# A change to a kernel

A Trainium2 kernel in raw Bass. Each change is traced through the code before it is run; then its result is given, and at the end why.

## The inputs

From the reference program:

~~~python
D_MODEL = 1024
BATCH = 1
SEQ = 256
DEPTH = 2
GRID_W = 64
CTX_LEN = 256
N_HEADS = 8
Q_LORA = 256
KV_LORA = 128
QK_NOPE = 64
QK_ROPE = 32
V_HEAD = 64
ATT_WIDTH = N_HEADS * V_HEAD
ATT_SCALE = (QK_NOPE + QK_ROPE) ** -0.5
ROPE_BASE = 10000.0
Q_BLOCK = 128
FOURIER_WIDTH = 256
POOL_WINDOWS = (2, 4, 8, 16)
POOL_GROUP = 64
POOL_WIDTH = POOL_GROUP * len(POOL_WINDOWS)
N_BRANCH = 3
IN_WIDTH = Q_LORA + KV_LORA + QK_ROPE + FOURIER_WIDTH + POOL_WIDTH + N_BRANCH * D_MODEL
SPLITS = (Q_LORA, Q_LORA + KV_LORA, Q_LORA + KV_LORA + QK_ROPE,
          Q_LORA + KV_LORA + QK_ROPE + FOURIER_WIDTH,
          Q_LORA + KV_LORA + QK_ROPE + FOURIER_WIDTH + POOL_WIDTH)
PEER_HEADS = 8
N_KEYS = 128
N_EXPERTS = N_KEYS * N_KEYS
PEER_QDIM = 256
PEER_TOPK = 16
TOKEN_BLOCK = 128
EPS = 1e-6
DEPTH_2 = 1
HEAD_DIM = 64
ATT_WIDTH_2 = D_MODEL // 2
RWKV_WIDTH = D_MODEL - ATT_WIDTH_2
ATT_HEADS = ATT_WIDTH_2 // HEAD_DIM
RWKV_HEADS = RWKV_WIDTH // HEAD_DIM
AAA_LORA = 64
def setup_inputs(seed=0):
    out = dict(first_inputs(seed))
    for name, value in second_inputs(seed + 1).items():
        if name != "x":
            out[name + "_2"] = value
    return out
def setup_inputs(seed=0):
    import zlib
    import numpy as np
    out = dict(_drawn_inputs(seed))
    spreads = {}
    factors = {'ctx': 3.729,
     'b_mod': 3.685,
     'norm1_g': 5.989,
     'norm2_g': 4.273,
     'b_gate': 8.0,
     'q_norm_g': 8.0,
     'kv_norm_g': 8.0,
     'pool_scale': 7.913,
     'final_g': 2.793,
     'norm1_g_2': 4.937,
     'q_norm_g_2': 8.0,
     'k_norm_g_2': 8.0,
     'w_decay_up_2': 7.856,
     'k_k_2': 5.664,
     'k_a_2': 4.375,
     'lnx_g_2': 8.0,
     'lnx_b_2': 33.274,
     'norm2_g_2': 8.0,
     'peer_w_query_2': 3.573,
     'peer_sub_keys1_2': 3.729,
     'peer_sub_keys2_2': 3.695,
     'peer_u_2': 4.027,
     'peer_v_2': 3.595}
    for name, (base, spread) in spreads.items():
        noise = np.random.default_rng([zlib.crc32(name.encode()), seed]).standard_normal(out[name].shape)
        drawn = base * np.exp(spread * noise) if base else spread * noise
        out[name] = __import__('jax').numpy.asarray(drawn.astype(out[name].dtype))
    for name, factor in factors.items():
        out[name] = (out[name] * factor).astype(out[name].dtype)
    return out
~~~

## The kernel

This version passes the check below. Parts that the changes do not touch are left out, as marked.

~~~python
import math
import numpy as np
import concourse.bass as bass
import concourse.mybir as mybir
from contextlib import ExitStack
F32 = mybir.dt.float32
U32 = mybir.dt.uint32
I32 = mybir.dt.int32
ALU = mybir.AluOpType
ACT = mybir.ActivationFunctionType
AX = mybir.AxisListType.X
M, AD, SU = ALU.mult, ALU.add, ALU.subtract
D = 1024
NEG = -3.0e38
ATT_SCALE = 96 ** -0.5
# ... lines 16 to 61 left out
GROUP0 = ("zeros", "ident", "iota")
GROUP1 = ("cos", "sin", "pool", "rcos", "rsin")
GROUP2 = ("dist", "lcnt", "tri", "msk", "sel", "selT", "hblk")
WIDTH = {"zeros": 16, "ident": 128, "iota": 16, "cos": 512, "sin": 512, "pool": 2048, "rcos": 32, "rsin": 32,
# ... lines 66 to 72 stand in the diff
GK = 16
LAG = GK + 2
NEXT = 128
class Ring:
    def __init__(self, ids):
        self.ids, self.turn = ids, 0
# ... lines 79 to 83 left out
        self.i, self.n, self.at, self.ap = i, n, at, ap
class Mem:
    def __init__(self, arena, *ranges):
        self.arena, self.free = arena, [list(r) for r in ranges]
# ... lines 88 to 103 left out
class Walk:
    def __init__(self, e, K):
        self.e, self.K, self.S = e, K, K.S
        self.got, self.put, self.known, self.latest, self.before = {}, {}, {}, None, None
        self.uses = [0] * 8
        self.rings = {k: Ring(v) for k, v in RINGS.items()}
        self.ring = self.rings["wide"]
        self.slots = {k: Ring(v) for k, v in SLOTS.items()}
# ... lines 112 to 116 left out
    def wait_ge(self, sem, value):
        if value > self.known.get(sem.name, 0):
            self.e.wait_ge(sem, value)
            self.known[sem.name] = value
    def next(self, sem, n=1):
        self.got[sem.name] = self.got.get(sem.name, 0) + n
        return sem, self.got[sem.name]
    def inc(self, sem, n=1):
        self.put[sem.name] = self.put.get(sem.name, 0) + n
        self.before, self.latest = self.latest, (sem, self.put[sem.name])
        return sem, n
# ... lines 128 to 130 left out
        at = self.before if inc else self.latest
# ... lines 132 to 134 left out
        self.K.marks[name] = self.latest
    def bank(self, ring=None):
        ring = ring or self.ring
        i = ring.ids[ring.turn % len(ring.ids)]
        ring.turn += 1
        self.uses[i] += 1
        return Bank(i, self.uses[i], self.K.psum[:, 512 * i:512 * i + 512])
    def vacant(self, b):
        return self.S.free[b.i], b.n - 1
    def full(self, b):
        return self.S.full[b.i], b.n
    def drained(self, b):
        return self.S.free[b.i], b.n
    def fill(self, b):
        self.before, self.latest = self.latest, (self.S.full[b.i], b.n)
        return self.S.full[b.i], 1
    def drain(self, b):
        self.before, self.latest = self.latest, (self.S.free[b.i], b.n)
        return self.S.free[b.i], 1
# ... lines 154 to 163 left out
    def weave(self, front, back, rate, rings=("front", "back"), slots=(None, None), done=()):
        ring, slot = self.ring, self.slot
# ... lines 166 to 195 left out
        self.ring, self.slot = ring, slot
    def at(self, cost, stage):
        for n, said in enumerate(stage):
            self.cost = cost[n] if isinstance(cost, list) else cost
            yield said
    def run(self, stage):
        for _ in stage:
# ... lines 203 to 221 left out
    def units_of(self, n):
        for _ in range(n):
            yield
    def begin(self):
        pass
    def modvec(self, l, at, js):
        yield from self.units_of(len(js))
    def modhalf(self, at, vectors):
        yield from self.units_of(4 * len(vectors) + 2)
# ... lines 231 to 254 left out
    def qkvs(self, l, m, jobs):
        yield from self.latents(l, m, *jobs[0])
        for n, job in enumerate(jobs):
            yield from self.products(l, m, *job)
            if n + 1 < len(jobs):
# ... lines 260 to 266 stand in the diff
        yield from self.units_of(8 * (3 + len(srcs)))
    def gate_first(self, l, MX, ga, ty, AT):
        yield from self.units_of(8)
    def project(self, l, who, MX, ty):
# ... lines 271 to 328 left out
    def main(self):
        K, A, NB = self.K, self.K.A, self.K.NB
        GR, BG, BCR, GR2 = K.GR, K.BG, K.BCR, K.GR2
        area = lambda *ranges: Mem(K.arena, *ranges)
# ... lines 333 to 335 left out
        def temps(mem):
            return dict(qt=mem(768), kt=mem(768), kvt=mem(1024), junk=mem(256), rt=mem(3, 128), CQ=mem(2, 128), CK=mem(128))
        def peer_top(mem):
            m = dict(SV=mem(16, 16), SI=mem(16, 16, dt=U32), SF=mem(16, 16), tmp=mem(4, 128), CA=mem(8, 256),
                     TS=mem(8, 16), TP=mem(8, 16, dt=U32), TI=mem(2, 8, 16, dt=U32), ES=mem(2, 8, 16), s8=mem(8), s8b=mem(8))
# ... lines 341 to 347 stand in the diff
        QT, AFP = m0(8, 256), m0(8, 256)
        AT, FT, PL = AFP[:, 0:4, :], AFP[:, 4:6, :], AFP[:, 6:8, :]
        T0 = BG + 9216
        mx = area((GR2, BG))
        HTx, KTx, VVx = mx(8, 256), mx(8, 256), mx(2, 512)
        def query_costs(q, p, d, g):
            first, pick = 4 * [q] + [p] + 5 * [d], 13 * [g]
# ... lines 355 to 357 left out
        def mix_rest(l, who, HT, HP):
# ... lines 359 to 361 left out
            mem = area((T0, NB))
# ... lines 363 to 368 left out
        def start1():
            self.affine(K.arena[:, T0:T0 + 64], 0, HTx)
            self.affine(K.arena[:, T0:T0 + 64], 1, HTc)
            self.fence()
            for c0, n in ((0, 512), (512, 416)):
                yield from self.tok_major(0, c0, n, lambda i: K.H2[:, i, c0:c0 + n], (HTx, HTc))
            self.fence()
            self.small_weights(0)
            tm = temps(area((T0, NB)))
            yield from self.qkvs(0, tm, [(t, zrow(t), QT if t < 2 else None, (KTx, KTc)[t // 2], (VVx, VVc)[t // 2]) for t in range(4)])
            self.small_done()
            self.fence()
            yield from self.attend(4, att_bufs(area((T0, NB))), QT, [(KTx, VVx), (KTc, VVc)], AT)
            self.fence()
        pm = area((after_c, NB))
        QA, pt, HTp = pm(16, 256), peer_top(pm), pm(8, 256)
        def ctx_mix(queries):
            yield from queries
            yield from self.at(pick_costs(1.2, 0.7, 1.0), self.peer_topk(0, 1, pt, QA))
            self.fence()
            tm = temps(area((T0, NB)))
            self.small_weights(0)
# ... lines 391 to 397 stand in the diff
            yield from self.at(pick_costs(1.2, 0.8, 1.2), self.peer_topk(0, 3, pt, QA))
            self.fence()
        MX, ga = K.arena[:, T0:T0 + 2048].rearrange("p (k n) -> p k n", n=256), K.arena[:, T0 + 2048:T0 + 4096].rearrange("p (k n) -> p k n", n=256)
        L1E = T0 + 4096
        def x_mix():
# ... lines 403 to 417 left out
            mem = area((L1E, NB))
# ... lines 419 to 432 left out
        self.run(self.modvec(0, NB - 2048, [2]))
        self.run(cols(1))
        self.run(self.modvec(0, NB - 2048, [3]))
# ... lines 436 to 442 stand in the diff
        done = self.until(queries, (0, 0))
        self.weave(self.gather([0, 1, 2, 3], tables, gelu, [(0, 0, 5), (0, 0, 5), (0, 1, 5), (0, 1, 5)]),
                   ctx_then_x(queries), RATE0, done=done)
        self.folded(4)
        self.fence()
        self.slot, self.ring = self.slots["three"], self.rings["wide"]
        self.keys_in()
        def x_second():
            yield from self.modulate(1, A["norm1_g"][1], 0, 1, HTx)
            self.fence()
            yield from self.tok_major(1, 256, 160, lambda i: K.H2[:, 2 + i, 256:416], (HTx,))
            self.fence()
            self.small_weights(1)
            tm = temps(area((BG, BG + 2048), (L1E, NB)))
            yield from self.qkvs(1, tm, [(t, zrow(t), None, KTx, VVx) for t in (2, 3)])
            self.small_done()
            self.fence()
            yield from self.attend(4, att_bufs(area((BG, BG + 2048), (L1E, NB))), QT, [(KTc, VVc), (KTx, VVx)], AT)
            self.fence()
            yield from self.gate_first(1, MX, ga, area((L1E, NB))(256), AT)
# ... lines 463 to 469 stand in the diff
        self.run(self.modulate(1, A["norm2_g"][1], 3, 0, HTc))
        self.fence()
        self.slot, self.ring = self.slots["two"], self.rings["back"]
# ... lines 473 to 489 left out
        self.weave(self.gather([0, 1], tables, gelu, [(1, 0, 5), (1, 0, 5)]), queries_then_second(queries), RATE1, done=done)
        self.folded(6)
        self.fence()
        self.slot, self.ring = self.slots["three"], self.rings["wide"]
# ... lines 494 to 509 left out
        self.weave(recur_and_first(), self.attend2(), 2.0, rings=("step", "attend"))
        self.fence()
        self.run(self.first_state())
        for bt in range(4):
            self.weave(self.steps(bt % 2, bt), preps(bt + 1) if bt < 3 else iter(()), 2.25, rings=("step", "prep"))
        self.fence()
        self.ring = self.rings["most"]
        self.run(self.close())
        self.fence()
        self.ring = self.rings["wide"]
# ... lines 520 to 525 left out
        self.slot, self.ring = self.slots["two"], self.rings["back"]
# ... lines 527 to 536 left out
def heads(a, n=64):
    return a.rearrange("p (h n) -> p h n", n=n)
def eight(a):
    return a.unsqueeze(2).to_broadcast([128, 8, 64])
def twice(a):
    return heads(a).unsqueeze(2).to_broadcast([128, 8, 2, 64])
def units4(a):
    return a.rearrange("p (n i) -> p n i", i=128)
# ... lines 545 to 556 left out
class Vector(Walk):
    def tt(self, o, a, b, op, inc=None, free=False):
        if not free:
            self.follow(inc)
        self.e.tensor_tensor(o, a, b, op).then_inc(*(inc or self.inc(self.S.vec)))
    def ts(self, o, a, s1, s2, op0, op1, inc=None, free=False):
        if not free:
            self.follow(inc)
        if s2 is None:
            self.e.tensor_scalar(o, a, s1, None, op0).then_inc(*(inc or self.inc(self.S.vec)))
        else:
            self.e.tensor_scalar(o, a, s1, s2, op0, op1).then_inc(*(inc or self.inc(self.S.vec)))
    def stt(self, o, a, s, b, op0, op1, inc=None, free=False, accum=None):
# ... lines 570 to 572 left out
    def copy(self, o, a, inc=None):
        self.follow(inc)
        self.e.tensor_copy(o, a).then_inc(*(inc or self.inc(self.S.vec)))
    def red(self, o, a, op, inc=None):
        self.follow(inc)
        self.e.tensor_reduce(o, a, AX, op).then_inc(*(inc or self.inc(self.S.vec)))
    def recip(self, o, a, inc=None):
        self.follow(inc)
        self.e.reciprocal(o, a).then_inc(*(inc or self.inc(self.S.vec)))
    def memset(self, o, v, inc=None):
# ... lines 583 to 588 left out
        K, S = self.K, self.S
# ... lines 590 to 592 left out
        self.tt(K.svb, K.svb, K.cv, M, inc=self.inc(S.silu))
# ... lines 594 to 597 left out
        K, S = self.K, self.S
        rs = K.small[:, t:t + 1]
# ... lines 600 to 610 left out
        K = self.K
        c = cols[:, 0:32].rearrange("p (j i w) -> p j i w", i=4, w=2)
        scale = cols[:, 32 + 8 * who:40 + 8 * who]
# ... lines 614 to 617 left out
    def modvec(self, l, at, js):
        K, S = self.K, self.S
        m = 2 if l < 2 else 1
        for j in js:
            bias, md = K.arena[0:m, at + 512 * (j % 2):at + 512 * (j % 2) + 512], K.arena[0:m, at + 1024 + 512 * (j % 2):at + 1536 + 512 * (j % 2)]
            b = self.bank()
            self.wait_ge(*self.full(b))
            self.wait_ge(*self.next(S.bias_in[j % 2], 16))
            stored = self.got.get(S.mod_out[j % 2].name, 0)
            if stored:
                self.wait_ge(S.mod_out[j % 2], stored)
            self.got[S.mod_out[j % 2].name] = stored + 16
            self.tt(md, b.ap[0:m, :], bias, AD, inc=self.drain(b))
            self.mark(("bias", l, j))
            yield
    def modhalf(self, at, vectors):
        K, S = self.K, self.S
        bias, md = K.arena[0:1, at:at + 512], K.arena[0:1, at + 512:at + 1024]
# ... lines 636 to 643 left out
        last = None
        for n in range(len(vectors)):
# ... lines 646 to 649 left out
            last = b
# ... lines 651 to 659 left out
        S = self.S
# ... lines 661 to 665 left out
        K, S = self.K, self.S
# ... lines 667 to 682 left out
    def tok_major(self, l, c0, n, dst, HTs):
        self.load()
        for i in range(2 * len(HTs)):
            b = self.bank()
            if i % 2 == 0:
                self.wait_ge(*self.full(b))
                self.copy(dst(i), b.ap[:, 0:n], inc=self.drain(b))
# ... lines 690 to 693 left out
        K = self.K
# ... lines 695 to 703 left out
        self.tt(x2, r[2], r[0], AD, inc=turned and self.inc(turned))
    def latents(self, l, m, t, z, QT, KT, VV):
        K, S = self.K, self.S
        parts = ([(0, 256)] if QT is not None else []) + ([(256, 128)] if KT is not None else [])
        for c0, w in parts:
            zc, rs = z[:, c0:c0 + w], K.small[:, 8 + c0 // 256:9 + c0 // 256]
# ... lines 710 to 713 left out
    def products(self, l, m, t, z, QT, KT, VV):
        for on, dst, w in ((QT, m["qt"], 384), (KT, m["kvt"], 512)):
            if on is not None:
                for j in range(2):
                    b = self.bank()
                    self.wait_ge(*self.full(b))
                    self.copy(dst[:, w * j:w * j + w], b.ap[:, 0:w], inc=self.drain(b))
                yield
    def turns(self, l, m, t, z, QT, KT, VV):
        S, n = self.S, t % 2
# ... lines 724 to 730 left out
        if KT is not None:
# ... lines 732 to 737 left out
            self.copy(kt3[:, :, 64:96], kr.unsqueeze(1).to_broadcast([128, 8, 32]), inc=self.inc(S.k_ready))
            self.copy(VV[:, n, :].rearrange("p (h c) -> p h c", c=64), kv3[:, :, 64:128])
            for j in range(2):
                self.bank()
# ... lines 742 to 778 stand in the diff
        for f in range(2):
            for c in range(2):
                self.bank()
            yield
        for c in range(2):
            b = self.bank()
            self.wait_ge(*self.full(b))
            self.copy(FT[:, c, :], b.ap[:, 0:256], inc=self.drain(b))
# ... lines 787 to 790 left out
        for g in range(4):
            r = slice(64 * (g % 2), 64 * (g % 2) + 64)
            b = self.bank()
            self.wait_ge(*self.full(b))
            self.ts(PL[r, g // 2, :], b.ap[r, 0:256], K.cols2[r, l, 27 + g // 2:28 + g // 2], None, M, None, inc=self.drain(b))
        yield
    def gates(self, l, srcs, MX, gs, ty, HT):
        for j in range(8):
            self.load()
            first = True
            for i in range(3):
# ... lines 802 to 807 left out
                self.wait_ge(*self.full(b))
                if first:
                    self.tt(MX[:, j, :], gs[i], b.ap[:, 0:256], M, inc=self.drain(b))
                else:
                    self.tt(ty, gs[i], b.ap[:, 0:256], M, inc=self.drain(b))
                    self.tt(MX[:, j, :], MX[:, j, :], ty, AD)
                first = False
                yield
    def gate_first(self, l, MX, ga, ty, AT):
        self.load()
        for j in range(8):
            b = self.bank()
            self.wait_ge(*self.full(b))
            self.tt(ty, ga[:, j, :], b.ap[:, 0:256], M, inc=self.drain(b))
            self.tt(MX[:, j, :], MX[:, j, :], ty, AD)
            yield
    def project(self, l, who, MX, ty):
        n0, g, g_in = self.row()
        self.wait_ge(*g_in)
        for c in range(2):
            self.load()
            for i in range(2):
                b = self.bank()
                self.wait_ge(*self.full(b))
                self.tt(ty, b.ap, g[:, 512 * c:512 * c + 512], M, inc=self.drain(b))
# ... lines 833 to 845 left out
    def peer_first(self, t, m, blk):
        S = self.S
        b = self.bank()
        yield
        self.wait_ge(*self.full(b))
# ... lines 851 to 854 left out
    def top16(self, v, ix, src, tmp, b=None):
        e, S, n = self.e, self.S, len(v)
# ... lines 857 to 877 left out
        for j in range(n):
            self.wait_ge(*step[j])
            last = b is not None and j == n - 1
# ... lines 881 to 883 left out
        K, S = self.K, self.S
# ... lines 885 to 926 left out
        K, S = self.K, self.S
# ... lines 928 to 971 left out
        K, S = self.K, self.S
# ... lines 973 to 983 left out
        K, S = self.K, self.S
        self.held = (n0, self.gr, g_in), (n1, sc, sc_in), (n2, self.sh, sh_in) = self.row(), self.row(), self.row()
# ... lines 986 to 998 left out
        K, S = self.K, self.S
        x, h, rs = K.XR[:, t, :], K.H2[:, t, :], K.small[:, t:t + 1]
        self.norm_scale(rs, D)
        self.stt(x, x, rs, K.final_g, M, M, inc=self.inc(S.final_x))
# ... lines 1003 to 1005 left out
        self.tt(h, h, self.sh, AD, inc=self.inc(S.modulated))
# ... lines 1007 to 1020 left out
        K = self.K
# ... lines 1022 to 1035 left out
        K, S = self.K, self.S
        ss, mx, nm, rs = K.small[:, 0:8], K.small[:, 8:16], K.small[:, 16:24], K.small[:, 24:32]
# ... lines 1038 to 1053 left out
        inner, out = Ring(self.ring.ids[:-1]), Ring(self.ring.ids[-1:])
        def scores(t, h):
            b = self.bank(inner)
            bi = K.BI[:, h % 2, :]
            if h > 1 or t:
                self.wait_ge(S.prob2, 8 * t + h - 1)
            self.stt(bi, K.dist[:, t, :], 2.0 ** -(h + 1), K.lcnt[:, t, :], M, AD)
            yield
            self.wait_ge(*self.full(b))
            self.stt(bi, b.ap[:, 0:256], 0.125, bi, M, AD, inc=self.drain(b))
            self.red(mx[:, h:h + 1], bi, ALU.max)
            self.ts(nm[:, h:h + 1], mx[:, h:h + 1], -1.0, None, M, None, inc=self.inc(S.row_max))
            yield
            yield
        def values(t, h):
            self.bank(inner)
            yield
            yield
            yield
# ... lines 1073 to 1085 left out
        K, S = self.K, self.S
# ... lines 1087 to 1139 left out
        K, S = self.K, self.S
# ... lines 1141 to 1151 left out
        self.tt(Q, K.ident.unsqueeze(1).to_broadcast([128, 4, 128]), Mt, SU, inc=self.inc(S.inverse0))
# ... lines 1153 to 1179 left out
        self.tt(Q, Q, units4(b.ap), SU, inc=self.drain(b))
# ... lines 1181 to 1184 left out
        self.memset(self.K.ST, 0.0, inc=self.inc(self.S.state))
        yield
    def steps(self, bf, bt):
        K, S = self.K, self.S
# ... lines 1189 to 1205 left out
        K, S = self.K, self.S
# ... lines 1207 to 1226 left out
class Tensor(Walk):
    zs, rows_of, latent_of = {}, {}, {}
    def mm(self, o, l, r, start, stop):
        return self.e.matmul(o, l, r, start=start, stop=stop)
    def turn4(self, b, src, fill=True):
        n = len(src)
        for i, (o, x) in enumerate(src):
            ins = self.e.transpose(o, x, self.K.ident)
            if i == n - 1 and fill:
                ins.then_inc(*self.fill(b))
# ... lines 1237 to 1242 left out
    def modvec(self, l, at, js):
        K = self.K
        m, c0 = (2, 0) if l < 2 else (1, 2)
        for j in js:
            s = self.load()
            w = s.ap.rearrange("p (k n) -> p k n", n=512)
            b = self.bank()
            self.wait_ge(*s.at)
            self.wait_ge(*self.vacant(b))
            for k in range(8):
                i = self.mm(b.ap[0:m, :], K.svb[:, k, c0:c0 + m], w[:, k, :], k == 0, k == 7)
            i.then_inc(*self.fill(b))
            self.rows_of[j] = b
            self.mark(("w", s.i, s.n))
            yield
    def modhalf(self, at, vectors):
        K, S = self.K, self.S
# ... lines 1260 to 1277 left out
        K, S = self.K, self.S
# ... lines 1279 to 1284 left out
    def modcols(self, at, cols, j):
        K = self.K
# ... lines 1287 to 1290 left out
        for i in range(4):
            ins = self.mm(b.ap[:, 2 * i:2 * i + 2], md[:, 128 * i:128 * i + 128], K.ident[0:2, 0:2], True, True)
# ... lines 1293 to 1295 left out
        K, S = self.K, self.S
# ... lines 1297 to 1307 left out
    def tok_major(self, l, c0, n, dst, HTs):
# ... lines 1309 to 1311 left out
        for i in range(2 * len(HTs)):
            HT = HTs[i // 2]
            b = self.bank()
            self.wait_ge(*self.vacant(b))
            for k in range(8):
                ins = self.mm(b.ap[:, 0:n], HT[:, k, 128 * (i % 2):128 * (i % 2) + 128], w[:, k, 0:n], k == 0, k == 7)
            ins.then_inc(*self.fill(b))
# ... lines 1319 to 1330 left out
        S = self.S
        parts = ([(0, 2)] if QT is not None else []) + ([(256, 1)] if KT is not None else [])
        for c0, nk in parts:
# ... lines 1334 to 1339 left out
    def products(self, l, m, t, z, QT, KT, VV):
        sq = self.sq
        if QT is not None:
            self.wait_ge(*self.drained(self.latent_of[0]))
            for j in range(2):
# ... lines 1345 to 1348 left out
                i.then_inc(*self.fill(bj))
            self.queries_in = bj
            yield
        if KT is not None:
            self.wait_ge(*self.drained(self.latent_of[256]))
            for j in range(2):
                bj = self.bank()
                self.wait_ge(*self.vacant(bj))
                self.mm(bj.ap, m["CK"], sq.ukv[:, 512 * j:512 * j + 512], True, True).then_inc(*self.fill(bj))
            yield
    def turns(self, l, m, t, z, QT, KT, VV):
        S = self.S
# ... lines 1361 to 1371 left out
        if KT is not None:
            kt3 = m["kt"].rearrange("p (h c) -> p h c", c=96)
            self.wait_ge(*self.next(S.k_ready))
            for j in range(2):
                bj = self.bank()
                self.wait_ge(*self.vacant(bj))
# ... lines 1378 to 1422 stand in the diff
        turned = []
        for f, km in enumerate((K.kcos, K.ksin)):
            for c in range(2):
# ... lines 1426 to 1429 left out
                i.then_inc(*self.fill(b))
# ... lines 1431 to 1434 left out
        for c in range(2):
# ... lines 1436 to 1442 left out
            i.then_inc(*self.fill(b))
            yield
        pooled = []
        for g in range(4):
# ... lines 1447 to 1450 left out
            i.then_inc(*self.fill(b))
            pooled.append(b)
            yield
        for g in range(4):
# ... lines 1455 to 1458 left out
            self.mm(b.ap[r, 0:256], sq.grp[:, g, :], pz[:, g, :], True, True).then_inc(*self.fill(b))
        self.small_done()
        yield
    def gates(self, l, srcs, MX, gs, ty, HT):
        for j in range(8):
            s = self.load()
            self.wait_ge(*s.at)
            for i in range(3):
# ... lines 1467 to 1469 left out
                for k in range(8):
                    ins = self.mm(b.ap[:, 0:256], wg[:, k, :], HT[:, k, :], k == 0, k == 7)
                ins.then_inc(*self.fill(b))
# ... lines 1473 to 1477 left out
                nk = BRANCH[i][1]
                o = (3584, 3072, 3328)[i]
                wy = s.ap[:, o:o + 128 * nk].rearrange("p (k n) -> p k n", n=128)
                for k in range(nk):
                    ins = self.mm(b.ap[:, 0:256], wy[:, k, :], srcs[i][:, k, :], k == 0, k == nk - 1)
                ins.then_inc(*self.fill(b))
# ... lines 1484 to 1486 left out
    def gate_first(self, l, MX, ga, ty, AT):
# ... lines 1488 to 1490 left out
        for j in range(8):
# ... lines 1492 to 1495 left out
            i.then_inc(*self.fill(b))
# ... lines 1497 to 1499 left out
    def project(self, l, who, MX, ty):
        self.row()
        for c in range(2):
# ... lines 1503 to 1505 left out
            for i in range(2):
                b = self.bank()
                self.wait_ge(*self.vacant(b))
                for k in range(8):
                    ins = self.mm(b.ap, MX[:, k, 128 * i:128 * i + 128], w[:, k, :], k == 0, k == 7)
# ... lines 1511 to 1515 left out
        S = self.S
# ... lines 1517 to 1534 left out
        K = self.K
# ... lines 1536 to 1544 left out
        for _ in range(5):
# ... lines 1546 to 1548 left out
        for _ in range(ha, hb, 4):
            for _ in range(5):
                yield
        for _ in range(6):
# ... lines 1553 to 1559 left out
        K, S = self.K, self.S
# ... lines 1561 to 1583 left out
        for _ in range(3):
            self.row()
    def second_norm(self, t):
        K, S = self.K, self.S
# ... lines 1588 to 1597 left out
        K = self.K
# ... lines 1599 to 1614 left out
        K = self.K
# ... lines 1616 to 1632 left out
        K, S = self.K, self.S
# ... lines 1634 to 1642 left out
        inner, out = Ring(self.ring.ids[:-1]), Ring(self.ring.ids[-1:])
        def scores(t, h):
            b = self.bank(inner)
            self.wait_ge(*self.vacant(b))
            self.mm(b.ap[:, 0:256], K.QT2[0:64, h, 128 * t:128 * t + 128], K.KT2[0:64, h, :], True, True).then_inc(*self.fill(b))
            yield
            yield
            yield
        def values(t, h, ab):
            b = self.bank(inner)
            self.wait_ge(S.prob2, 8 * t + h + 1)
            self.wait_ge(*self.vacant(b))
            self.turn4(b, [(b.ap[:, 128 * i:128 * i + 128], K.PB2[h % 2][:, 128 * i:128 * i + 128]) for i in range(2)])
            yield
            yield
            self.wait_ge(*self.drained(b))
            for i in range(2):
                ins = self.mm(ab.ap[:, 64 * h:64 * h + 64], K.PT2[h % 2][:, 128 * i:128 * i + 128], K.Z2[:, i, 1024 + 64 * h:1088 + 64 * h], i == 0, i == 1)
            if h == 7:
                ins.then_inc(*self.fill(ab))
            yield
# ... lines 1664 to 1673 left out
        K, S = self.K, self.S
# ... lines 1675 to 1713 left out
        K, S = self.K, self.S
# ... lines 1715 to 1778 left out
        prod(K.AR, Q, rows=pr)
# ... lines 1780 to 1786 left out
        K, S = self.K, self.S
# ... lines 1788 to 1829 left out
        K, S = self.K, self.S
# ... lines 1831 to 1841 left out
        K, S = self.K, self.S
# ... lines 1843 to 1849 left out
class Scalar(Walk):
    def act(self, o, i, f, inc=None, scale=1.0, bias=0.0, accum=None, free=False):
        if not free:
            self.follow(inc)
        self.e.activation(o, i, f, bias=bias, scale=scale, accum_out=accum).then_inc(*(inc or self.inc(self.S.act)))
    def evict(self, b, o, i, scale=1.0):
        self.wait_ge(*self.full(b))
        self.act(o, i, ACT.Copy, scale=scale, inc=self.drain(b))
    def fence(self):
        K, S = self.K, self.S
        self.act(K.token_s, K.token_s2, ACT.Copy, inc=self.inc(S.fence_scalar))
# ... lines 1861 to 1875 left out
        K, S = self.K, self.S
# ... lines 1877 to 1883 left out
        self.act(K.svb, K.cv, ACT.Sigmoid, inc=self.inc(S.silu_sig))
        self.wait_ge(*self.next(S.x_in, 16 * 5))
    def tables(self):
        K, S = self.K, self.S
# ... lines 1888 to 1892 left out
        K, S = self.K, self.S
# ... lines 1894 to 1901 left out
    def modvec(self, l, at, js):
        K, S = self.K, self.S
        m = 2 if l < 2 else 1
        for j in js:
            md = K.arena[0:m, at + 1024 + 512 * (j % 2):at + 1536 + 512 * (j % 2)]
            b = self.bank()
            self.wait_ge(*self.drained(b))
            latest = self.latest
            self.e.dma_start(K.modd[2 * l:2 * l + m, 512 * j:512 * j + 512], md).then_inc(*self.inc(S.mod_out[j % 2], 16))
            self.latest = latest
            yield
    def modhalf(self, at, vectors):
        K, S = self.K, self.S
# ... lines 1915 to 1920 left out
        last = None
        for n in range(len(vectors)):
# ... lines 1923 to 1927 left out
            last = b
# ... lines 1929 to 1934 left out
        S = self.S
        self.act(junk, x, ACT.Square, accum=o, inc=self.inc(S.norm_squares))
        self.wait_ge(*self.next(S.norm_mean))
        self.act(o, o, ACT.Sqrt, inc=self.inc(S.norm_root))
# ... lines 1939 to 1944 left out
        K, S = self.K, self.S
# ... lines 1946 to 1963 left out
    def latents(self, l, m, t, z, QT, KT, VV):
        K = self.K
        parts = ([(0, 256, 24, 2)] if QT is not None else []) + ([(256, 128, 26, 1)] if KT is not None else [])
        for c0, w, col, nk in parts:
            self.norm_scale(z[:, c0:c0 + w], K.small[:, 8 + c0 // 256:9 + c0 // 256], m["junk"][:, 0:w])
            b = self.bank()
            self.wait_ge(*self.full(b))
            for k in range(nk):
                o = m["CQ"][:, k, :] if nk == 2 else m["CK"]
                self.act(o, b.ap[:, 128 * k:128 * k + 128], ACT.Copy, scale=K.cols2[:, l, col + k:col + k + 1],
                         inc=self.drain(b) if k == nk - 1 else None)
# ... lines 1975 to 1981 left out
    def turns(self, l, m, t, z, QT, KT, VV):
        n = t % 2
        for dst in (QT, KT):
            if dst is not None:
                for j in range(2):
                    b = self.bank()
                    self.evict(b, dst[0:96, 4 * j:4 * j + 4, 128 * n:128 * n + 128], b.ap[0:96, :].rearrange("p (i n) -> p i n", n=128))
# ... lines 1989 to 2020 stand in the diff
            for c in range(2):
                b = self.bank()
                self.evict(b, cz[:, f, c, :], b.ap[:, 0:256], scale=1.0 if f == 0 else -1.0)
# ... lines 2024 to 2034 left out
    def gates(self, l, srcs, MX, gs, ty, HT):
        K = self.K
        used = [None] * 3
        for j in range(8):
            self.load()
            for i in range(3):
                b = self.bank()
                self.wait_ge(*self.full(b))
# ... lines 2043 to 2045 left out
                self.act(g_, b.ap[:, 0:256], ACT.Sigmoid, bias=K.cols2[:, l, 8 * i + j:8 * i + j + 1], inc=self.drain(b))
# ... lines 2047 to 2078 left out
        for _ in range(6):
            yield
    def peer_pick(self, t, ha, hb):
        K, S = self.K, self.S
        for _ in range(1 + 5 * len(range(ha, hb, 4)) + 6):
            yield
        gt = K.GT[:, t, 16 * ha:16 * hb].rearrange("p (h k) -> p h k", k=16)
        self.wait_ge(*self.next(S.gate_shift))
        self.act(gt, gt, ACT.Exp, inc=self.inc(S.gate_exp))
# ... lines 2088 to 2093 left out
        K, S = self.K, self.S
# ... lines 2095 to 2124 left out
        K, S = self.K, self.S
# ... lines 2126 to 2131 left out
    def second_norm(self, t):
        K, S = self.K, self.S
        x, h, rs = K.XR[:, t, :], K.H2[:, t, :], K.small[:, t:t + 1]
# ... lines 2135 to 2151 left out
        for _ in range(4):
# ... lines 2153 to 2155 left out
        K, S = self.K, self.S
        ss, nm, rs = K.small[:, 0:8], K.small[:, 16:24], K.small[:, 24:32]
# ... lines 2158 to 2166 left out
        def scores(t, h):
            self.bank(inner)
            yield
            yield
            self.wait_ge(*self.next(S.row_max))
            self.act(K.PB2[h % 2], K.BI[:, h % 2, :], ACT.Exp, bias=nm[:, h:h + 1], accum=rs[:, h:h + 1], inc=self.inc(S.prob2))
            yield
        def values(t, h):
            b = self.bank(inner)
            yield
            self.evict(b, K.PT2[h % 2], b.ap[:, 0:256])
            yield
            yield
# ... lines 2180 to 2288 left out
class Pool(Walk):
    def modhalf(self, at, vectors):
        K, A, S = self.K, self.K.A, self.S
        self.settled()
        for n, (l, j) in enumerate(vectors):
            cs = slice(512 * j, 512 * j + 512)
            rows = (A["w_mod"][l] if l < 2 else A["ada_w_2"][0])[:, cs].rearrange("(p k) n -> p k n", k=8)
            biases = A["b_mod"][l:l + 1, :] if l < 2 else A["ada_b_2"][0:1, :]
            for half in range(2):
                self.halves_in += 1
                if self.halves_in > 2:
                    self.wait_ge(*K.marks["sums", self.halves_in - 2])
                self.e.dma_start(K.wbuf[2][:, 2048 * half:2048 * half + 2048].rearrange("p (k n) -> p k n", n=512),
                                 rows[:, 4 * half:4 * half + 4, :]).then_inc(S.sums_in[half], 16)
            if n:
                self.wait_ge(*K.marks["sum bias", n - 1])
            self.e.dma_start(K.arena[0:1, at:at + 512], biases[0, cs].partition_broadcast(1)).then_inc(S.sum_bias, 16)
            yield from self.units_of(4)
        yield from self.units_of(2)
# ... lines 2308 to 2335 left out
class Sync(Walk):
# ... lines 2337 to 2348 left out
    def modvec(self, l, at, js):
        K, A, S = self.K, self.K.A, self.S
        m = 2 if l < 2 else 1
        src = A["w_mod"][l] if l < 2 else A["ada_w_2"][0]
        biases = A["b_mod"][l:l + 1, :] if l < 2 else A["ada_b_2"][0:1, :]
        if l:
            self.settled()
        for j in js:
            cs = slice(512 * j, 512 * j + 512)
            if j > 1:
                self.wait_ge(*K.marks["bias", l, j - 2])
            self.e.dma_start(K.arena[0:m, at + 512 * (j % 2):at + 512 * (j % 2) + 512],
                             biases[0, cs].partition_broadcast(m)).then_inc(S.bias_in[j % 2], 16)
            self.fetch(self.load(), lambda a: a.rearrange("p (k n) -> p k n", n=512), src[:, cs].rearrange("(p k) n -> p k n", k=8))
            yield
# ... lines 2364 to 2366 left out
    def small_weights(self, l):
        A = self.K.A
# ... lines 2369 to 2391 left out
    def second_consts(self):
        K, A, S = self.K, self.K.A, self.S
# ... lines 2394 to 2398 left out
    def second_mu(self):
        K, A, S = self.K, self.K.A, self.S
# ... lines 2401 to 2414 left out
    def second_rows(self):
        K, A, S = self.K, self.K.A, self.S
# ... lines 2417 to 2434 left out
def memory(nc, ctx, K):
    K.NB = NB = 53200
    K.arena = arena = ctx.enter_context(nc.sbuf_tensor("arena", [128, NB], F32))
# ... lines 2438 to 2502 left out
    ab = GR + 4096
# ... lines 2504 to 2525 left out
def semaphores(nc, ctx):
    S = Sems()
    one = lambda name: ctx.enter_context(nc.semaphore(name))
# ... lines 2529 to 2532 left out
    S.const_in, S.silu_sig, S.silu, S.x_in = one("const_in"), one("silu_sig"), one("silu"), one("x_in")
    S.sums_in, S.sum_bias, S.half_read = several("sums_in", 2), one("sum_bias"), one("half_read")
    S.bias_in, S.mod_out = several("bias_in", 2), several("mod_out", 2)
# ... lines 2536 to 2542 stand in the diff
    S.sum_read, S.tile_done, S.keys_in = one("sum_read"), one("tile_done"), one("keys_in")
    S.full, S.free = several("full", 8), several("free", 8)
    S.mu_in, S.second_in, S.rows_in, S.final_in, S.final_x = one("mu_in"), one("second_in"), one("rows_in"), one("final_in"), one("final_x")
# ... lines 2546 to 2551 left out
def program(nc, A, out, dbg):
    with ExitStack() as ctx:
# ... lines 2554 to 2559 left out
        def _(eng):
            Vector(eng, K).main()
        @block.tensor
        def _(eng):
            Tensor(eng, K).main()
        @block.scalar
        def _(eng):
            Scalar(eng, K).main()
        @block.gpsimd
        def _(eng):
            Pool(eng, K).main()
        @block.sync
        def _(eng):
# ... lines 2573 to 2602 left out
def build(nc, arrays, debug=None):
    A = {k: nc.dram_tensor("in_" + k, a.shape, mybir.dt.from_np(a.dtype), kind="ExternalInput").ap()
# ... lines 2605 to 2618 left out
~~~

## The check

Each version is built for the chip and then run in the instruction-level simulator with its race detector on. The run must end, and the outputs must be finite and agree with the reference within bounds. A version can fail by a data race, a semaphore race, a deadlock, NaN or inf, wrong values, a read of memory that it has not written, or a refusal by the build. The simulator fills memory that was never written with NaN and refuses most reads of bytes that still belong to an earlier tile.

## Change 1, to the kernel above

~~~diff
--- before.py
+++ after.py
@@ -66,7 +66,7 @@
          "dist": 512, "lcnt": 512, "tri": 512, "msk": 1024, "sel": 512, "selT": 512, "hblk": 8}
 RINGS = {"wide": [0, 1, 2, 3, 4, 5, 6, 7], "front": [0, 1, 2, 3], "back": [4, 5, 6, 7],
          "attend": [3, 4, 5, 6], "prep": [3, 4, 5], "step": [0, 1, 2],
-         "most": [0, 1, 2, 3, 4, 5], "few": [6, 7]}
+         "most": [0, 1, 2, 3, 4, 5], "five": [0, 1, 2, 3, 4], "few": [6, 7], "last": [5, 6, 7]}
 SLOTS = {"three": [0, 1, 2], "two": [0, 1], "third": [2]}
 BRANCH = (("w_oa", 4), ("w_ob", 2), ("w_oc", 2))
 ND = NU = 4
@@ -260,7 +260,10 @@
                 yield from self.latents(l, m, *jobs[n + 1])
             yield from self.turns(l, m, *job)
     def attend(self, nk, bufs, QT, kvs, AT):
-        yield from self.units_of(82)
+        yield from self.units_of(38)
+    def attend_rings(self):
+        ids = self.ring.ids
+        return Ring(ids[:2]), Ring(ids[2:-1]), Ring(ids[-1:])
     def spread(self, l, PL, FT, z, cz, pz):
         yield from self.units_of(9)
     def gates(self, l, srcs, MX, gs, ty, HT):
@@ -341,7 +344,7 @@
             m["TF"] = m["tmp"][:, 0:2, :].rearrange("p s (h k) -> p s h k", k=16)
             return m
         def att_bufs(mem):
-            return [mem(512) for _ in range(2)], [mem(512) for _ in range(2)], mem(512)
+            return [mem(4, 256) for _ in range(2)], [mem(512) for _ in range(3)]
         m0 = area((BG, NB))
         HTc, KTc, VVc = m0(8, 256), m0(8, 256), m0(2, 512)
         after_c = BG + 5120
@@ -391,7 +394,7 @@
             yield from self.at(1.4, self.qkvs(0, tm, [(t, zrow(t), QT, None, None) for t in (2, 3)]))
             self.small_done()
             self.fence()
-            yield from self.at(0.45, self.attend(2, att_bufs(area((T0, NB))), QT, [(KTc, VVc)], AT))
+            yield from self.at(0.97, self.attend(2, att_bufs(area((T0, NB))), QT, [(KTc, VVc)], AT))
             self.fence()
             yield from mix_rest(0, 1, HTc, HTc)
             yield from self.at(query_costs(2.8, 1.0, 0.8, 0.6), self.peer_q(0, 2, pt, HTc, QA))
@@ -436,7 +439,7 @@
         self.run(cols(2))
         self.run(cols(3))
         self.tables_there()
-        self.weave(start1(), self.modvec(0, NB - 2048, range(4, 12)), 0.13, slots=("two", "third"))
+        self.weave(start1(), self.modvec(0, NB - 2048, range(4, 12)), 0.2, rings=("five", "last"), slots=("two", "third"))
         self.run(mix_rest(0, 0, HTx, HTp))
         self.slot, self.ring = self.slots["two"], self.rings["back"]
         queries = self.at(query_costs(3.2, 1.2, 0.7, 0.5), self.peer_q(0, 0, pt, HTp, QA))
@@ -463,7 +466,7 @@
             self.fence()
             yield from self.project(1, 0, MX, area((L1E, NB))(512))
         vectors = [(2, j) for j in range(12)]
-        self.weave(x_second(), self.modhalf(K.H2R, vectors), 0.55, rings=("most", "few"), slots=("two", "third"))
+        self.weave(x_second(), self.modhalf(K.H2R, vectors), 0.85, rings=("most", "few"), slots=("two", "third"))
         self.fence()
         pm = area((BG + 2048, NB))
         QA, pt = pm(16, 256), peer_top(pm)
@@ -742,37 +745,37 @@
             yield
     def attend(self, nk, bufs, QT, kvs, AT):
         K, S = self.K, self.S
-        rs, nm, mx = K.small[:, 16:24], K.small[:, 24:32], K.small[:, 32:40]
-        PB, PT, at = bufs
-        inner, out = Ring(self.ring.ids[:-1]), Ring(self.ring.ids[-1:])
-        def scores(t, h):
-            b = self.bank(inner)
-            yield
+        rs, nm, mx = K.small[:, 16:32], K.small[:, 32:36], K.small[:, 36:40]
+        PT, PB = bufs
+        first, second, out = self.attend_rings()
+        for s in range(19):
+            if s < 16:
+                b, k = self.bank(first), s % 4
+                self.wait_ge(*self.full(b))
+                self.red(mx[:, k:k + 1], b.ap[:, 0:128 * nk], ALU.max)
+                self.ts(nm[:, k:k + 1], mx[:, k:k + 1], -ATT_SCALE, None, M, None, inc=self.inc(S.row_max))
+                yield
+            if s % 4 == 2 and s > 2:
+                if s % 8 == 6:
+                    ab = self.bank(out)
+                yield
+            if 2 <= s < 18:
+                bt = self.bank(second)
+                if s % 2 == 0:
+                    self.wait_ge(*self.full(bt))
+                    self.copy(PT[(s - 2) // 2 % 2][:, 0:nk, 0:128], bt.ap[:, 0:128 * nk].rearrange("p (i n) -> p i n", n=128), inc=self.drain(bt))
+                yield
+        self.wait_ge(*self.drained(b))
+        self.wait_ge(*self.full(bt))
+        self.recip(rs, rs)
+        for t in range(2):
+            self.copy(heads(PB[t]), eight(rs[:, 8 * t:8 * t + 8]), inc=self.inc(S.shares))
+        self.wait_ge(*self.drained(ab))
+        for t in range(2):
+            b = self.bank(first)
             self.wait_ge(*self.full(b))
-            self.red(mx[:, h:h + 1], b.ap[:, 0:128 * nk], ALU.max)
-            self.ts(nm[:, h:h + 1], mx[:, h:h + 1], -ATT_SCALE, None, M, None, inc=self.inc(S.row_max))
-            yield
-            yield
-            return b
-        def values(t, h):
-            b = self.bank(inner)
-            yield
-            if h % 2 == 0:
-                self.wait_ge(*self.full(b))
-                self.copy(PT[h % 2][:, 0:128 * nk], b.ap[:, 0:128 * nk], inc=self.drain(b))
-            yield
-        for t in range(2):
-            ab = self.bank(out)
-            for h in range(9):
-                if h < 8:
-                    bs = yield from scores(t, h)
-                if h > 0:
-                    yield from values(t, h - 1)
-            self.wait_ge(*self.full(ab))
-            self.wait_ge(*self.drained(bs))
-            self.recip(rs, rs)
-            self.tt(heads(at), heads(ab.ap), eight(rs), M, inc=self.drain(ab))
-            b = self.bank(inner)
+            at = AT[:, :, 128 * t:128 * t + 128]
+            self.tt(at, at, units4(b.ap), M, inc=self.drain(b))
             yield
     def spread(self, l, PL, FT, z, cz, pz):
         K = self.K
@@ -1378,45 +1381,45 @@
                 self.turn4(bj, [(bj.ap[0:96, 128 * i:128 * i + 128], kt3[:, 4 * j + i, :]) for i in range(4)])
             yield
     def attend(self, nk, bufs, QT, kvs, AT):
-        PB, PT, at = bufs
-        inner, out = Ring(self.ring.ids[:-1]), Ring(self.ring.ids[-1:])
-        def scores(t, h):
-            b = self.bank(inner)
+        PT, PB = bufs
+        first, second, out = self.attend_rings()
+        made = {}
+        for s in range(19):
+            if s < 16:
+                h, t = s // 2, s % 2
+                b = made[s] = self.bank(first)
+                self.wait_ge(*self.vacant(b))
+                for i, (KT, _) in enumerate(kvs):
+                    ins = self.mm(b.ap[:, 256 * i:256 * i + 256], QT[0:96, h, 128 * t:128 * t + 128], KT[0:96, h, :], True, True)
+                ins.then_inc(*self.fill(b))
+                yield
+            if s % 4 == 2 and s > 2:
+                p = (s - 6) // 4
+                if p % 2 == 0:
+                    ab = self.bank(out)
+                    self.wait_ge(*self.vacant(ab))
+                self.wait_ge(*self.drained(was))
+                self.wait_ge(*self.drained(bt))
+                for i in range(nk):
+                    for e in range(2):
+                        h = 2 * p + e
+                        ins = self.mm(ab.ap[64 * e:64 * e + 64, 256 * (p % 2):256 * (p % 2) + 256], kvs[i // 2][1][:, i % 2, 64 * h:64 * h + 64],
+                                      PT[e][:, i, :], i == 0, i == nk - 1)
+                if p % 2 == 1:
+                    ins.then_inc(*self.fill(ab))
+                yield
+            if 2 <= s < 18:
+                was = bt if s > 2 else None
+                bt = self.bank(second)
+                self.wait_ge(*self.drained(made[s - 2]))
+                self.wait_ge(*self.vacant(bt))
+                self.turn4(bt, [(bt.ap[:, 128 * i:128 * i + 128], PB[(s - 2) % 3][:, 128 * i:128 * i + 128]) for i in range(nk)])
+                yield
+        for t in range(2):
+            b = self.bank(first)
+            self.wait_ge(*self.next(self.S.shares))
             self.wait_ge(*self.vacant(b))
-            for i, (KT, _) in enumerate(kvs):
-                ins = self.mm(b.ap[:, 256 * i:256 * i + 256], QT[0:96, h, 128 * t:128 * t + 128], KT[0:96, h, :], True, True)
-            ins.then_inc(*self.fill(b))
-            yield
-            yield
-            yield
-            return b
-        def values(t, h, bs, ab):
-            b = self.bank(inner)
-            self.wait_ge(*self.drained(bs))
-            self.wait_ge(*self.vacant(b))
-            self.turn4(b, [(b.ap[:, 128 * i:128 * i + 128], PB[h % 2][:, 128 * i:128 * i + 128]) for i in range(nk)])
-            yield
-            yield
-            self.wait_ge(*self.drained(b))
-            for i in range(nk):
-                VV = kvs[i // 2][1]
-                ins = self.mm(ab.ap[:, 64 * h:64 * h + 64], PT[h % 2][:, 128 * i:128 * i + 128], VV[:, i % 2, 64 * h:64 * h + 64], i == 0, i == nk - 1)
-            if h == 7:
-                ins.then_inc(*self.fill(ab))
-        for t in range(2):
-            ab = self.bank(out)
-            self.wait_ge(*self.vacant(ab))
-            was = None
-            for h in range(9):
-                if h < 8:
-                    bs = yield from scores(t, h)
-                if h > 0:
-                    yield from values(t, h - 1, was, ab)
-                was = bs
-            self.wait_ge(*self.drained(ab))
-            b = self.bank(inner)
-            self.wait_ge(*self.vacant(b))
-            self.turn4(b, [(b.ap[:, 128 * i:128 * i + 128], at[:, 128 * i:128 * i + 128]) for i in range(4)])
+            self.turn4(b, [(b.ap[:, 128 * i:128 * i + 128], PB[t][:, 128 * i:128 * i + 128]) for i in range(4)])
             yield
     def spread(self, l, PL, FT, z, cz, pz):
         K, sq = self.K, self.sq
@@ -1989,32 +1992,34 @@
                 yield
     def attend(self, nk, bufs, QT, kvs, AT):
         K, S = self.K, self.S
-        rs, nm = K.small[:, 16:24], K.small[:, 24:32]
-        PB, PT, at = bufs
-        inner, out = Ring(self.ring.ids[:-1]), Ring(self.ring.ids[-1:])
-        def scores(t, h):
-            b = self.bank(inner)
-            yield
-            yield
-            self.wait_ge(*self.next(S.row_max))
-            self.act(PB[h % 2][:, 0:128 * nk], b.ap[:, 0:128 * nk], ACT.Exp, scale=ATT_SCALE, bias=nm[:, h:h + 1],
-                     accum=rs[:, h:h + 1], inc=self.drain(b))
-            yield
-        def values(t, h):
-            b = self.bank(inner)
-            yield
-            if h % 2 == 1:
-                self.evict(b, PT[h % 2][:, 0:128 * nk], b.ap[:, 0:128 * nk])
-            yield
+        rs, nm = K.small[:, 16:32], K.small[:, 32:36]
+        PT, PB = bufs
+        first, second, out = self.attend_rings()
+        held = None
+        for s in range(19):
+            if s < 16:
+                held = self.bank(first)
+                yield
+            if s % 4 == 2 and s > 2:
+                if s % 8 == 6:
+                    ab = self.bank(out)
+                else:
+                    q = (s - 10) // 8
+                    self.evict(ab, AT[:, 2 * q:2 * q + 2, :], ab.ap.rearrange("p (i n) -> p i n", n=256))
+                yield
+            if 2 <= s < 18:
+                bt = self.bank(second)
+                if s % 2 == 1:
+                    self.evict(bt, PT[(s - 2) // 2 % 2][:, 0:nk, 128:256], bt.ap[:, 0:128 * nk].rearrange("p (i n) -> p i n", n=128))
+            if s < 16:
+                h, t = s // 2, s % 2
+                self.wait_ge(*self.next(S.row_max))
+                self.act(PB[s % 3][:, 0:128 * nk], held.ap[:, 0:128 * nk], ACT.Exp, scale=ATT_SCALE, bias=nm[:, s % 4:s % 4 + 1],
+                         accum=rs[:, 8 * t + h:8 * t + h + 1], inc=self.drain(held))
+            if 2 <= s < 18:
+                yield
         for t in range(2):
-            self.bank(out)
-            for h in range(9):
-                if h < 8:
-                    yield from scores(t, h)
-                if h > 0:
-                    yield from values(t, h - 1)
-            b = self.bank(inner)
-            self.evict(b, AT[:, :, 128 * t:128 * t + 128], b.ap.rearrange("p (i n) -> p i n", n=128))
+            self.bank(first)
             yield
     def spread(self, l, PL, FT, z, cz, pz):
         for f in range(2):
@@ -2536,7 +2541,7 @@
     S.norm_squares, S.norm_mean, S.norm_root = one("norm_squares"), one("norm_mean"), one("norm_root")
     S.row, S.w = several("row", 4), several("w", 3)
     S.modulated, S.latent, S.q_turned, S.k_ready = one("modulated"), one("latent"), one("q_turned"), one("k_ready")
-    S.row_max, S.gate_shift, S.gate_exp, S.routed = one("row_max"), one("gate_shift"), one("gate_exp"), one("routed")
+    S.row_max, S.shares, S.gate_shift, S.gate_exp, S.routed = one("row_max"), one("shares"), one("gate_shift"), one("gate_exp"), one("routed")
     S.row_in_psum, S.down, S.activated, S.weighted = one("row_in_psum"), one("down"), one("activated"), one("weighted")
     S.down_in, S.up_in = several("down_in", ND), several("up_in", NU)
     S.diagonal, S.up_vector, S.up_tensor = one("diagonal"), one("up_vector"), one("up_tensor")
~~~

### Trace

1. Inventory, in order.
 - RINGS gains "five" [0-4] and "last" [5,6,7].
 - The base `attend` goes from 82 units to 38, and `attend_rings` is new.
 - `att_bufs` gives PT 2×(4,256) and PB 3×512.
 - The ctx cost is 0.97. The start1 weave has rate 0.2 and rings five/last. The x_second weave has rate 0.85.
 - Vector `attend`: rs=small[16:32], nm=32:36, mx=36:40; it copies even transposes, writes shares and scales AT.
 - Tensor `attend`: scores, value products straight into transposed form, transposes, share transposes.
 - Scalar `attend`: exps into PB[s%3], odd evictions, `ab` evictions into AT.
 - New semaphore `shares`.

2. Units. For s in 0..18, `s < 16` yields 16, `s % 4 == 2 and s > 2` yields at 6,10,14,18, which is 4, and `2 <= s < 18` yields 16. The tail yields 2. The total is 38 on Vector and Tensor. Scalar yields after `held`, in the middle branch, and in the last `if 2 <= s < 18`: 16+4+16+2=38. All match `units_of(38)`.

3. Bank counts.
 - `first`: 16+2 on all three engines.
 - `second`: 16 each.
 - `out`: Vector and Scalar take it at s=6,14. Tensor takes it at p=0 (s=6) and p=2 (s=14).
 - Each bank belongs to one sub-ring, so `uses` agree. Ring "five" splits [0,1],[2,3],[4]; "most" splits [0,1],[2,3,4],[5]; "back" splits [4,5],[6],[7]. No sub-ring is empty.

4. Space. The new buffers are 2·1024+3·512=3584 columns. `temps` in the same areas is 768+768+1024+256+384+256+128=3584. In `area((T0, NB))` the footprint therefore equals that of temps, which also runs woven with modvec at NB-2048. In the split area PT fills BG..BG+2048 exactly and PB takes 1536 at L1E. Temps placed first-fit leaves 1024+384+128=1536 there too. The body of Mem is left out, but the demand is no larger.

5. Can nm[k] be overwritten before its exp reads it? At s=4 Vector writes nm[0], read by exp 0. Vector first waits full for s=4. Tensor filled that bank after `vacant`, which is exp 2's drain, and exp 2 follows exp 0. The same holds at s=15 against exp 11. mx is read only by Vector, under `follow`. Closed.

6. PSUM score bank: Vector reads it in `red`, Scalar in exp. `row_max` is incremented by `ts`, which follows `red`, and Scalar waits for it before `act`. The two reads never overlap, so the collision the Trainium skill describes in "PSUM — Partial Sum Buffer" for two engines on a bank and quadrant does not arise.

7. PB[s%3] rewrite. s=3 writes PB[0], read by transpose u=0. Scalar's evict at s=3 waits full of u=1, and PE matmuls complete in program order (the Trainium skill, "TensorE: Matmul & The Clock Gate"). s=4 writes PB[1], read by u=1, already waited at s=3. s=15 writes PB[0], read by u=12: the evict at s=15 waits u=13. The read side is `drained(made[s - 2])`, that is exp u done. Closed.

8. PT. u=0 (s=2) goes by Vector to PT[0][.., 0:128], and u=1 by Scalar to 128:256. At s=6 Tensor waits `was` (s=4, u=2, Vector) and `bt` (s=5, u=3, Scalar). Each engine's earlier copies are followed, so u=0..3 are all in. The rewrite by u=4 at s=6 waits full of a transpose issued after the value products, so the reads are over. For s=18, `was` is from s=16 (u=14) and `bt` from s=17 (u=15). Closed.

9. Do the interleaved value groups break each other's written bits? Order at p=0, nk=4: i=0 e=0 start, i=0 e=1 start, i=1 e=0 accumulate. e=0 writes partitions 0-63, e=1 writes 64-127. By the Trainium skill's PSUM page a start clears bits over the bank times the quadrants written, so e=1's start leaves quadrants 0-1 alone. p=1's start clears bits of columns 0:256 too, but their data stays and p=0 is finished. Correct sums. Each output is 64 partitions × 256 columns, with contraction over 128 keys.

10. `ab` handover. p=1 (s=10) fills, and Scalar evicts into AT[:,0:2,:] from (i n), n=256, matching columns 256*(p%2). s=14 waits `vacant(ab)`. s=18 evicts AT[:,2:4,:]. Row 64e+c, chunk p is head 2p+e: the layout of the old transposed output.

11. Tail. Vector waits `drained(b)`, exp 15, so every rs column (8t+h) is written. `full(bt)` is u=15, so PB[0..2] have been read. `recip` runs, then PB[t] is filled with 1/rs per head over 64 columns. `follow` orders the copy after recip. Tensor waits shares values 1 and 2, then transposes: row 64e+c of block i gives 1/rs of head 2i+e by query. `drained(ab)` orders Scalar's AT writes before `tt`. `at` is [128,4,128] and `units4(b.ap)` is the same. Only one operand is in PSUM. AT for t=0 and t=1 are separate columns.

12. Semaphores. `free` of a first bank is incremented by Scalar in the loop and Vector in the tail, with Tensor's vacant wait between. For `second` = [6] alone, Vector's and Scalar's increments alternate, and each transpose waits `vacant` first, so increments are ordered. `shares` has one producer and one consumer. `row_max` still gets 16 increments and 16 waits.

13. Deadlock? The exp of s=0 sits after the yield, before `held` of s=1. Tensor's scores 2 and transpose u=0 need exp 0, which needs only row_max 0. With one second bank, transpose u=1 at s=3 needs Vector's copy at s=2, whose own wait is for u=0. Scalar at s=3 waits full of u=1, then row_max 3; scores 3 need exp 1, already issued at s=1. Values at s=6 precede the Scalar and Vector work that needs them. A woven back unit falls at the same unit boundary on all engines, and every dependency found points to an earlier or the same unit without a cycle. The modvec unit uses one bank of "last", disjoint from "five".

14. Other operands. `small` still ends at column 40. `rs` now covers old nm, with both old ranges inside 16:40 and fences around the calls. The semaphore total is partly left out, and one is added.

15. Weighing. No fault emerged. The riskiest access is the three-deep PB reuse together with the shares written over PB[0] and PB[1]. It is closed by the odd-step `self.evict(bt, ...)` wait and by `self.wait_ge(*self.full(bt))` before the recip. The interleaved start flags are closed by quadrant separation. The remaining doubt lies in left-out weave and Mem lines. The forecast is a pass.

Verdict before the run: it passes the check (chance of passing: 87 in 100).

### Result

The version passed the check. It also gave the right result on a Trainium2 chip.

## Why change 1 passed

A near version failed with a data race:

~~~text
RaceCondition: Single-core race (core 0)
READ(arena) without proper synchronization with prior op WRITE(arena) which is DVE instruction #143, but this READ is only synchronized with DVE instructions through #142.
Prior Instruction I-428 : DVE TensorCopy wait:S[row_max]>=9 out=[dt.float32@arena_set+47970:[[53200, 128], [256, 4], [1, 128]]] in=[dt.float32@ps_set+1024:[[4096, 128], [1, 512]]]  update:S[free2]++1
[cut]
~~~

From that version to this one:

~~~diff
--- before.py
+++ after.py
@@ -1399,4 +1399,5 @@
                     ab = self.bank(out)
                     self.wait_ge(*self.vacant(ab))
+                self.wait_ge(*self.drained(was))
                 self.wait_ge(*self.drained(bt))
                 for i in range(nk):
@@ -1413,6 +1414,4 @@
                 self.wait_ge(*self.drained(made[s - 2]))
                 self.wait_ge(*self.vacant(bt))
-                if s == 17:
-                    self.wait_ge(*self.drained(was))
                 self.turn4(bt, [(bt.ap[:, 128 * i:128 * i + 128], PB[(s - 2) % 3][:, 128 * i:128 * i + 128]) for i in range(nk)])
                 yield
~~~

At each value product Tensor reads a PT buffer whose halves come from two engines. Vector copies even transposes into columns 0:128, and Scalar evicts odd ones into 128:256. `self.wait_ge(*self.drained(bt))` waits only on the drain of the latest transpose, which is Scalar's. `self.wait_ge(*self.drained(was))` covers Vector's.

The near version lacked the second wait at the products and waited on `was` only at `s == 17`. Its message names a DVE TensorCopy that waits `row_max>=9`, reads PSUM column 1024 (bank 2) and increments `free2`. In the first attend that fits the copy at s=8: u=6, PT[1], bank 2 of [2,3]. The unordered reader is likely the e=1 product at s=10; the message does not name it. There `bt` is u=7 and `was` is u=6. The score at s=10 waits for exp 8, which waits for `row_max` 9, so Vector is known only through its preceding `ts`. That fits "only synchronized with DVE instructions through #142".

The product at s=6 has the same shape; why it was not the one reported is not shown. The rule comes from the message and the code: a reader must be ordered after every writer's completion, and at s=10 Scalar's drain did not cover Vector's copy.

The trace in hindsight. Step 8 decided it. It names both writers, Vector's u=2 through `was` and Scalar's u=3 through `bt`, and follows the pair to s=18, where they are u=14 and u=15. Step 15 ranks the PB reuse as riskiest, while the near version broke at the PT wait that step 8 had closed. Step 4 rests on the left-out body of Mem and step 13 on the left-out weave; steps 5, 8 and 11 lean on `follow`, printed only in part. The pass settles those doubts for the simulator, and the reported correct chip run agrees.

To carry over. When two engines each write half of a buffer that a third reads, check that the reader is ordered after the latest write of each writer at every read, not only after the last bank drained.
